# Re-timing of the attention schedule: placement of the C mixer, compressed-branch and output-transpose steps, and the rank of the B probability step

A Trainium2 kernel in raw Bass, reviewed for correctness before it was run.

## The reference

~~~python
import math
import jax, jax.numpy as jnp
from jax import lax
import numpy as np
D_MODEL = 1024
BATCH = 1
SEQ = 256
DEPTH = 2
HEAD_DIM = 64
N_HEADS = 4
MIX_WIDTH = N_HEADS * HEAD_DIM
N_MIXERS = 4
ROPE_THETA = 500000.0
ROPE_FRACTION_DEN = 4
Q_BLOCK = 128
SPARSE_Q_BLOCK = 32
DIFF_DIM = HEAD_DIM // 2
MOBA_BLOCK = 256
MOBA_TOPK = 3
NSA_CMP_LEN = 32
NSA_CMP_STRIDE = 16
NSA_SLC_BLOCK = 64
NSA_TOPN = 16
NSA_WINDOW = 512
NSA_KV_DIM = HEAD_DIM
FFN_HIDDEN = -(-8 * D_MODEL // (3 * 256)) * 256
NEG_INF = -1e30
BIG = 1e30
RMS_EPS = 1e-6
IN_SPLITS = (MIX_WIDTH,) * 10 + (NSA_KV_DIM,) * 6 + (3 * N_HEADS,)
IN_COLS = sum(IN_SPLITS)
kernel_name = "hybrid_gated_sparse_attention_trunk"
def _rms_norm(x, g):
    xf = x.astype(jnp.float32)
    y = xf * lax.rsqrt(jnp.mean(xf * xf, axis=-1, keepdims=True) + RMS_EPS)
    return (y * g.astype(jnp.float32)).astype(x.dtype)
def _rope(x, pos):
    d = x.shape[-1]
    r = d // ROPE_FRACTION_DEN
    half = r // 2
    inv = ROPE_THETA ** (-jnp.arange(half, dtype=jnp.float32) * 2.0 / r)
    ang = pos.astype(jnp.float32)[:, None] * inv[None, :]
    cos, sin = jnp.cos(ang), jnp.sin(ang)
    xf = x.astype(jnp.float32)
    x1, x2 = xf[..., :half], xf[..., half:r]
    out = jnp.concatenate([x1 * cos - x2 * sin, x2 * cos + x1 * sin, xf[..., r:]], axis=-1)
    return out.astype(x.dtype)
def _heads(t):
    b, s, _ = t.shape
    return t.reshape(b, s, N_HEADS, -1).transpose(0, 2, 1, 3)
def _merge_heads(o):
    b, h, s, d = o.shape
    return o.transpose(0, 2, 1, 3).reshape(b, s, h * d)
def _masked_softmax(s, mask):
    s = jnp.where(mask, s.astype(jnp.float32), NEG_INF)
    m = jnp.max(s, axis=-1, keepdims=True)
    e = jnp.where(mask, jnp.exp(s - m), 0.0)
    return e / jnp.maximum(jnp.sum(e, axis=-1, keepdims=True), 1e-30)
def _sweep(fn, seq, blk):
    return lax.map(fn, jnp.arange(seq // blk, dtype=jnp.int32) * blk)
def _unblock(y):
    n, b, h, c, d = y.shape
    return jnp.transpose(y, (1, 2, 0, 3, 4)).reshape(b, h, n * c, d)
def _stick_breaking(q, k, v):
    b, h, s, d = q.shape
    scale = 1.0 / math.sqrt(d)
    kpos = jnp.arange(s, dtype=jnp.int32)
    def blk(c0):
        qb = lax.dynamic_slice_in_dim(q, c0, Q_BLOCK, axis=2)
        z = jnp.einsum('bhqd,bhkd->bhqk', qb, k).astype(jnp.float32) * scale
        qpos = c0 + jnp.arange(Q_BLOCK, dtype=jnp.int32)
        mask = kpos[None, :] < qpos[:, None]
        log1m = jnp.where(mask, jax.nn.log_sigmoid(-z), 0.0)
        between = lax.cumsum(log1m, axis=3, reverse=True) - log1m
        a = jnp.where(mask, jnp.exp(jax.nn.log_sigmoid(z) + between), 0.0)
        return jnp.einsum('bhqk,bhkd->bhqd', a.astype(v.dtype), v)
    return _unblock(_sweep(blk, s, Q_BLOCK))
def _diff_attention(q1, q2, k1, k2, v, lam):
    b, h, s, d = q1.shape
    scale = 1.0 / math.sqrt(d)
    kpos = jnp.arange(s, dtype=jnp.int32)
    def blk(c0):
        qpos = c0 + jnp.arange(Q_BLOCK, dtype=jnp.int32)
        mask = kpos[None, :] <= qpos[:, None]
        q1b = lax.dynamic_slice_in_dim(q1, c0, Q_BLOCK, axis=2)
        q2b = lax.dynamic_slice_in_dim(q2, c0, Q_BLOCK, axis=2)
        p1 = _masked_softmax(jnp.einsum('bhqd,bhkd->bhqk', q1b, k1).astype(jnp.float32) * scale, mask)
        p2 = _masked_softmax(jnp.einsum('bhqd,bhkd->bhqk', q2b, k2).astype(jnp.float32) * scale, mask)
        p = p1 - lam * p2
        return jnp.einsum('bhqk,bhkd->bhqd', p.astype(v.dtype), v)
    return _unblock(_sweep(blk, s, Q_BLOCK))
def _moba(q, k, v):
    b, h, s, d = q.shape
    scale = 1.0 / math.sqrt(d)
    nb = -(-s // MOBA_BLOCK)
    pad = nb * MOBA_BLOCK - s
    kb = jnp.pad(k, ((0, 0), (0, 0), (0, pad), (0, 0))).reshape(b, h, nb, MOBA_BLOCK, d)
    vb = jnp.pad(v, ((0, 0), (0, 0), (0, pad), (0, 0))).reshape(b, h, nb, MOBA_BLOCK, d)
    kmean = jnp.mean(kb.astype(jnp.float32), axis=3).astype(k.dtype)
    ksel = min(MOBA_TOPK, nb - 1)
    bi = jnp.arange(b)[:, None, None, None]
    hi = jnp.arange(h)[None, :, None, None]
    blk_ids = jnp.arange(nb, dtype=jnp.int32)
    off = jnp.arange(MOBA_BLOCK, dtype=jnp.int32)
    L = MOBA_BLOCK
    C = SPARSE_Q_BLOCK
    def blk(c0):
        qb = lax.dynamic_slice_in_dim(q, c0, C, axis=2)
        qpos = c0 + jnp.arange(C, dtype=jnp.int32)
        ob = c0 // MOBA_BLOCK
        k_own = lax.dynamic_index_in_dim(kb, ob, axis=2, keepdims=False)
        v_own = lax.dynamic_index_in_dim(vb, ob, axis=2, keepdims=False)
        s_own = jnp.einsum('bhqd,bhkd->bhqk', qb, k_own).astype(jnp.float32) * scale
        m_own = jnp.broadcast_to((ob * MOBA_BLOCK + off)[None, :] <= qpos[:, None], s_own.shape)
        if ksel == 0:
            p_own = _masked_softmax(s_own, m_own).astype(v.dtype)
            return jnp.einsum('bhqk,bhkd->bhqd', p_own, v_own)
        gate = jnp.einsum('bhqd,bhnd->bhqn', qb, kmean).astype(jnp.float32)
        gate = jnp.where(blk_ids < ob, gate, NEG_INF)
        _, idx = lax.top_k(gate, ksel)
        valid = idx < ob
        k_sel = kb[bi, hi, idx]
        v_sel = vb[bi, hi, idx]
        s_sel = jnp.einsum('bhqd,bhqnkd->bhqnk', qb, k_sel).astype(jnp.float32) * scale
        m_sel = jnp.broadcast_to(valid[..., None], s_sel.shape)
        sc = jnp.concatenate([s_sel.reshape(b, h, C, ksel * L), s_own], axis=-1)
        mk = jnp.concatenate([m_sel.reshape(b, h, C, ksel * L), m_own], axis=-1)
        p = _masked_softmax(sc, mk).astype(v.dtype)
        p_sel = p[..., :ksel * L].reshape(b, h, C, ksel, L)
        p_own = p[..., ksel * L:]
        return (jnp.einsum('bhqnk,bhqnkd->bhqd', p_sel, v_sel)
                + jnp.einsum('bhqk,bhkd->bhqd', p_own, v_own))
    return _unblock(_sweep(blk, s, C))
def _nsa(q, kc_tok, vc_tok, ks, vs, kw, vw, gates, kn_g, cmp_pe, cmp_w):
    b, h, s, d = q.shape
    scale = 1.0 / math.sqrt(d)
    pos = jnp.arange(s, dtype=jnp.int32)
    C = SPARSE_Q_BLOCK
    nc = (s - NSA_CMP_LEN) // NSA_CMP_STRIDE + 1
    cstart = NSA_CMP_STRIDE * jnp.arange(nc, dtype=jnp.int32)
    widx = cstart[:, None] + jnp.arange(NSA_CMP_LEN, dtype=jnp.int32)[None, :]
    cmp_end = cstart + (NSA_CMP_LEN - 1)
    def compress(t, pe, w):
        blocks = t[:, widx] + pe
        return blocks.reshape(b, nc, NSA_CMP_LEN * d) @ w
    kc = _rope(_rms_norm(compress(kc_tok, cmp_pe[0], cmp_w[0]), kn_g[0]), cmp_end)
    vc = compress(vc_tok, cmp_pe[1], cmp_w[1])
    ns = s // NSA_SLC_BLOCK
    ntop = min(NSA_TOPN, ns)
    ks = _rope(_rms_norm(ks, kn_g[1]), pos)
    ksb = ks.reshape(b, ns, NSA_SLC_BLOCK, d)
    vsb = vs.reshape(b, ns, NSA_SLC_BLOCK, d)
    sstart = NSA_SLC_BLOCK * jnp.arange(ns, dtype=jnp.int32)
    overlap = jnp.clip(jnp.minimum(cstart[:, None] + NSA_CMP_LEN, sstart[None, :] + NSA_SLC_BLOCK)
                       - jnp.maximum(cstart[:, None], sstart[None, :]), 0, None)
    cmp_to_slc = overlap.astype(jnp.float32) / NSA_CMP_STRIDE
    slc_ids = jnp.arange(ns, dtype=jnp.int32)
    slc_off = jnp.arange(NSA_SLC_BLOCK, dtype=jnp.int32)
    bi = jnp.arange(b)[:, None, None]
    kw = _rope(_rms_norm(kw, kn_g[2]), pos)
    kw_pad = jnp.pad(kw, ((0, 0), (NSA_WINDOW, 0), (0, 0)))
    vw_pad = jnp.pad(vw, ((0, 0), (NSA_WINDOW, 0), (0, 0)))
    woff = jnp.arange(NSA_WINDOW + C, dtype=jnp.int32)
    def blk(c0):
        qb = lax.dynamic_slice_in_dim(q, c0, C, axis=2)
        qpos = c0 + jnp.arange(C, dtype=jnp.int32)
        s_c = jnp.einsum('bhqd,bnd->bhqn', qb, kc).astype(jnp.float32) * scale
        p_c = _masked_softmax(s_c, cmp_end[None, :] <= qpos[:, None])
        o_c = jnp.einsum('bhqn,bnd->bhqd', p_c.astype(vc.dtype), vc)
        imp = jnp.einsum('bhqn,nj->bqj', p_c, cmp_to_slc)
        cur = qpos // NSA_SLC_BLOCK
        forced = ((slc_ids[None, :] == 0) | (slc_ids[None, :] == cur[:, None])
                  | (slc_ids[None, :] == cur[:, None] - 1))
        allowed = slc_ids[None, :] <= cur[:, None]
        score = jnp.where(allowed, jnp.where(forced, BIG, imp), NEG_INF)
        _, idx = lax.top_k(score, ntop)
        k_sel = ksb[bi, idx]
        v_sel = vsb[bi, idx]
        kpos_sel = idx[..., None] * NSA_SLC_BLOCK + slc_off
        m_s = (kpos_sel <= qpos[None, :, None, None]).reshape(b, 1, C, ntop * NSA_SLC_BLOCK)
        s_s = jnp.einsum('bhqd,bqnkd->bhqnk', qb, k_sel).astype(jnp.float32) * scale
        p_s = _masked_softmax(s_s.reshape(b, h, C, ntop * NSA_SLC_BLOCK), m_s)
        p_s = p_s.reshape(b, h, C, ntop, NSA_SLC_BLOCK).astype(v_sel.dtype)
        o_s = jnp.einsum('bhqnk,bqnkd->bhqd', p_s, v_sel)
        kwb = lax.dynamic_slice_in_dim(kw_pad, c0, NSA_WINDOW + C, axis=1)
        vwb = lax.dynamic_slice_in_dim(vw_pad, c0, NSA_WINDOW + C, axis=1)
        kp = c0 - NSA_WINDOW + woff
        m_w = ((kp[None, :] <= qpos[:, None]) & (kp[None, :] > qpos[:, None] - NSA_WINDOW)
               & (kp[None, :] >= 0))
        s_w = jnp.einsum('bhqd,bkd->bhqk', qb, kwb).astype(jnp.float32) * scale
        o_w = jnp.einsum('bhqk,bkd->bhqd', _masked_softmax(s_w, m_w).astype(vwb.dtype), vwb)
        return (o_c, o_s, o_w)
    o_c, o_s, o_w = _sweep(blk, s, C)
    return gates[0] * _unblock(o_c) + gates[1] * _unblock(o_s) + gates[2] * _unblock(o_w)
def setup_inputs(seed: int = 0) -> dict:
    key = jax.random.key(seed)
    ks = jax.random.split(key, 21)
    D, L = D_MODEL, DEPTH
    def nrm(k, shape, scale):
        return jax.random.normal(k, shape, jnp.float32) * scale
    def gain(k, shape):
        return 1.0 + nrm(k, shape, 0.05)
    return {
        "x": nrm(ks[0], (BATCH, SEQ, D), 1.0),
        "attn_norm_g": gain(ks[1], (L, D)),
        "w_in": nrm(ks[2], (L, D, IN_COLS), D ** -0.5),
        "diff_qn_g": gain(ks[3], (L, DIFF_DIM)),
        "diff_kn_g": gain(ks[4], (L, DIFF_DIM)),
        "diff_lam": nrm(ks[5], (L, 4, DIFF_DIM), 0.1),
        "diff_subln_g": gain(ks[6], (L, HEAD_DIM)),
        "moba_qn_g": gain(ks[7], (L, HEAD_DIM)),
        "moba_kn_g": gain(ks[8], (L, HEAD_DIM)),
        "nsa_qn_g": gain(ks[9], (L, HEAD_DIM)),
        "nsa_kn_g": gain(ks[10], (L, 3, NSA_KV_DIM)),
        "nsa_cmp_pe": nrm(ks[11], (L, 2, NSA_CMP_LEN, NSA_KV_DIM), 0.1),
        "nsa_cmp_w": nrm(ks[12], (L, 2, NSA_CMP_LEN * NSA_KV_DIM, NSA_KV_DIM), (NSA_CMP_LEN * NSA_KV_DIM) ** -0.5),
        "w_gate": nrm(ks[13], (L, N_MIXERS, D, D), D ** -0.5),
        "b_gate": nrm(ks[14], (L, N_MIXERS, D), 0.01),
        "w_branch": nrm(ks[15], (L, N_MIXERS, MIX_WIDTH, D), MIX_WIDTH ** -0.5),
        "w_out": nrm(ks[16], (L, D, D), D ** -0.5),
        "ffn_norm_g": gain(ks[17], (L, D)),
        "w_ffn_gate": nrm(ks[18], (L, D, FFN_HIDDEN), D ** -0.5),
        "w_ffn_up": nrm(ks[19], (L, D, FFN_HIDDEN), D ** -0.5),
        "w_ffn_down": nrm(ks[20], (L, FFN_HIDDEN, D), FFN_HIDDEN ** -0.5),
    }
def reference(x, attn_norm_g, w_in, diff_qn_g, diff_kn_g, diff_lam, diff_subln_g,
              moba_qn_g, moba_kn_g, nsa_qn_g, nsa_kn_g, nsa_cmp_pe, nsa_cmp_w,
              w_gate, b_gate, w_branch, w_out, ffn_norm_g, w_ffn_gate, w_ffn_up, w_ffn_down):
    b, s, _ = x.shape
    pos = jnp.arange(s, dtype=jnp.int32)
    split_at = [int(o) for o in np.cumsum(IN_SPLITS)[:-1]]
    for l in range(DEPTH):
        xn = _rms_norm(x, attn_norm_g[l])
        (sb_q, sb_k, sb_v, df_q, df_k, df_v, mb_q, mb_k, mb_v, ns_q,
         ns_kc, ns_vc, ns_ks, ns_vs, ns_kw, ns_vw, ns_g) = jnp.split(xn @ w_in[l], split_at, axis=-1)
        o_a = _stick_breaking(_heads(sb_q), _heads(sb_k), _heads(sb_v))
        lam_init = 0.8 - 0.6 * math.exp(-0.3 * l)
        dq = df_q.reshape(b, s, N_HEADS, 2, DIFF_DIM).transpose(3, 0, 2, 1, 4)
        dk = df_k.reshape(b, s, N_HEADS, 2, DIFF_DIM).transpose(3, 0, 2, 1, 4)
        dq = _rope(_rms_norm(dq, diff_qn_g[l]), pos)
        dk = _rope(_rms_norm(dk, diff_kn_g[l]), pos)
        lp = diff_lam[l].astype(jnp.float32)
        lam = jnp.exp(jnp.sum(lp[0] * lp[1])) - jnp.exp(jnp.sum(lp[2] * lp[3])) + lam_init
        o_b = _diff_attention(dq[0], dq[1], dk[0], dk[1], _heads(df_v), lam)
        o_b = _rms_norm(o_b, diff_subln_g[l]) * (1.0 - lam_init)
        mq = _rope(_rms_norm(_heads(mb_q), moba_qn_g[l]), pos)
        mk = _rope(_rms_norm(_heads(mb_k), moba_kn_g[l]), pos)
        o_c = _moba(mq, mk, _heads(mb_v))
        nq = _rope(_rms_norm(_heads(ns_q), nsa_qn_g[l]), pos)
        g_nsa = jax.nn.sigmoid(ns_g).reshape(b, s, 3, N_HEADS).transpose(2, 0, 3, 1)[..., None]
        o_d = _nsa(nq, ns_kc, ns_vc, ns_ks, ns_vs, ns_kw, ns_vw, g_nsa,
                   nsa_kn_g[l], nsa_cmp_pe[l], nsa_cmp_w[l])
        merged = None
        for i, o in enumerate((o_a, o_b, o_c, o_d)):
            g = jax.nn.sigmoid(xn @ w_gate[l, i] + b_gate[l, i])
            term = g * (_merge_heads(o) @ w_branch[l, i])
            merged = term if merged is None else merged + term
        x = x + merged @ w_out[l]
        hn = _rms_norm(x, ffn_norm_g[l])
        x = x + (jax.nn.silu(hn @ w_ffn_gate[l]) * (hn @ w_ffn_up[l])) @ w_ffn_down[l]
    return x
_drawn_inputs = setup_inputs
def setup_inputs(seed=0):
    import zlib
    import numpy as np
    out = dict(_drawn_inputs(seed))
    spreads = {}
    factors = {'moba_qn_g': 8.0, 'moba_kn_g': 8.0, 'nsa_qn_g': 6.484, 'nsa_kn_g': 7.597, 'b_gate': 8.0}
    for name, (base, spread) in spreads.items():
        noise = np.random.default_rng([zlib.crc32(name.encode()), seed]).standard_normal(out[name].shape)
        drawn = base * np.exp(spread * noise) if base else spread * noise
        out[name] = __import__('jax').numpy.asarray(drawn.astype(out[name].dtype))
    for name, factor in factors.items():
        out[name] = (out[name] * factor).astype(out[name].dtype)
    return out
~~~

## The kernel before

This version passed the check below.

Parts that the change does not touch are left out, as marked.

~~~python
import math
from contextlib import ExitStack
import numpy as np
from concourse import mybir
ALU = mybir.AluOpType
ACT = mybir.ActivationFunctionType
AX = mybir.AxisListType
F32 = mybir.dt.float32
F32R = mybir.dt.float32r
BF16 = mybir.dt.bfloat16
U16 = mybir.dt.uint16
P = 128
SEQ, D_MODEL, DEPTH = 256, 1024, 2
NT = SEQ // P
KT = D_MODEL // P
H, HD = 4, 64
MIX = H * HD
DD = HD // 2
IN_COLS = 10 * MIX + 6 * HD + 3 * H
FFN = 2816
FC = 256
NC = 512
CMP_LEN, CMP_STRIDE, NCMP = 32, 16, 15
EPS = 1e-6
NEG = -1e30
SBQ, SBV, DFQ, DFK, DFV, MBQ, MBK, MBV, NSQ = (MIX * i for i in (0, 2, 3, 4, 5, 6, 7, 8, 9))
NKC = 10 * MIX
NKS, NVS, NKW, NVW, NGT = (NKC + HD * i for i in (2, 3, 4, 5, 6))
G_DQ, G_DK, G_MQ, G_MK, G_NQ, G_KC, G_KS, G_KW, G_SUB = 0, 32, 64, 128, 192, 256, 320, 384, 448
C_ID, C_RS, C_R32, C_R64, C_CM, C_CZ, C_RC, C_REP, C_MK, C_END = 0, 128, 512, 544, 608, 640, 672, 704, 832, 1216
N_IN, N_GATE, N_FFN, N_DOWN = -(-IN_COLS // NC), 8, FFN // FC, FFN // P // 2
CHUNKS = ([("in", g, q) for g in range(N_IN) for q in range(4)]
          + [("gate", g, q) for g in range(N_GATE) for q in range(4)]
          + [("branch", i, c) for c in range(2) for i in range(4)]
          + [("out", q, c) for q, c in ((0, 0), (1, 0), (0, 1), (2, 0), (3, 0), (1, 1), (2, 1), (3, 1))]
          + [("ffn", j, q) for half in range(2) for j in range(2) for q in (2 * half, 2 * half + 1)]
          + [("ffn", j, q) for j in range(2, N_FFN) for q in range(4)]
          + [("down", j, c) for c in range(2) for j in range(N_DOWN)])
NCH = len(CHUNKS)
POOL_ADDS = (1, 0), (2, 0), (3, 0), (1, 1), (2, 1)
U_GATE, U_BR, U_OUT, U_FFN, U_DOWN = (next(n for n, c in enumerate(CHUNKS) if c[0] == k)
                                      for k in ("gate", "branch", "out", "ffn", "down"))
RESULTS = ([("proj", g) for g in range(N_IN)] + [("zg", g) for g in range(N_GATE)]
           + [("merge", (i, c)) for c in range(2) for i in range(4)] + [("xadd", ("out", c)) for c in range(2)]
           + [("act", j) for j in range(N_FFN)] + [("xadd", ("down", c)) for c in range(2)])
def bank_pair(l, step):
    return 2 * ((l * len(RESULTS) + RESULTS.index(step)) % 2)
EARLY = (-4, -3)
WARM_UP = 12
RAW, WR, LEAD = 4, 4, 2
STATS_0 = 3
TURNS = [("A", 0), ("A", 1), ("B", 0), ("B", 1), ("C", 0), ("C", 1), ("D", 0), ("D", 1), ("D", 2), ("D", 3)]
TURN_P = (21, 22, 32, 40, 43, 47, 52, 53, 55, 56)
TURN_AT = {33: "C", 41: "D"} | {CHUNKS.index(("ffn", j, 3)) + 9: j for j in range(N_FFN)}
def in_cols(g):
    return min(NC, IN_COLS - g * NC)
PLAN = {
    "stats": 1, "stats_f": 3, "lambda": 15, "x": (0, 0, 1, 2), "f": (-2, -1, 2, 3), "m": (-1, -1, 2, 3),
    "sig": (49, 53, 57, 57), "o": (23, 45, 48, 58), "subln": 40, "prep": (13, 18, 25), "ngate": 25, "Aq": 6,
    "Ak": 7, "Asm": (9, 9), "ssig": 10, "sscan": (11, 12), "smul": (12, 13),
    "Apdeal": (13, 13), "brs": 14, "Apjoin": (18, 19), "Apv": (22, 22), "Bq": 21, "Bk": 21,
    "Bsm": (22, 22, 30, 30), "Bp": (22, 25, 30, 32), "Bpdeal": (25, 33), "Bpjoin": (29, 36), "Bpv": (30, 30, 38, 38), "Bo": 39,
    "Cdeal": 24, "Cjoin": 30, "Csm": (35, 35), "Cp": (35, 38), "Cpdeal": (36, 39), "Cpjoin": (41, 45), "Cpv": (46, 46), "Dc": 27,
    "cbuild": 29, "ck": 30, "cks": 33, "kcprep": 34, "kct": 38, "cr": 35, "cs": 40, "cp": 40,
    "cpt": 43, "cpv": 51, "Ddeal": 33, "Djoin": 36, "Dsm": (42, 42, 46, 46), "Dp": (42, 42, 46, 47),
    "Dpdeal": (43, 43, 47, 48), "Dpjoin": (49, 50, 53, 54), "Dpv": (52, 52, 57, 57),
}
PAIRS = {"A": 2, "B": 4, "C": 2, "D": 4}
def own_transpose(step):
    return step[0] != "pair" or step[1][0] != "o" or step[1][1] == 1
def out_step(mixer):
    return ("o", mixer) if mixer == "B" else ("pair", ("o", "ABCD".index(mixer)))
def maps_of(mixer, n):
    if mixer == "B":
        rows = [slice(64 * (n % 2) + 32 * i, 64 * (n % 2) + 32 * i + 32) for i in range(2)]
        return 1, [(r, n // 2, 2 + n // 2) for r in rows]
    rows = [slice(64 * i, 64 * i + 64) for i in range(2)]
    if mixer == "D":
        return 1, [(r, n // 2, 2 + n % 2) for r in rows]
    return 0, [(r, n, 2 + n) for r in rows]
RANK = {
    "x0": 0, "f0": 0, "m0": 0, "proj": 4, "zg": 4, "merge": 2, "xadd": 0.5, "act": 4,
    "split": 5, "Dp": 6, "cpv": 3.5, "sig": 4.5, "Cpv": 3, "cbuild": 1.5, "kct": 2,
    "x": 0.5, "Bpv": 4.5, "ck": 3.5, "cs": 3.5, "prep": 0.5, "Csm": 3, "Dpv": 4.5,
    "lambda": 2.5, "stats": 1.5, "subln": 6, "Bsm": 4, "ngate": 1.5, "Cp": 3.5, "kcprep": 2, "f": 4,
    "Bp": 5.5, "smul": 2, "Apdeal": 0.2, "Bpdeal": 0.2, "deal": 5,
}
def steps():
    at = {u: [] for u in range(NCH + 2)}
    def put(u, *step):
        at[u].append(step)
    for kp in range(KT // 2):
        put(PLAN["x"][kp], "pair", ("x", kp))
        put(U_FFN + PLAN["f"][kp], "pair", ("f", kp))
        put(U_OUT + PLAN["m"][kp], "pair", ("m", kp))
    put(PLAN["stats"], "stats", "x")
    put(U_FFN + PLAN["stats_f"], "stats", "f")
    for g in range(N_IN):
        put(4 * g + 4, "proj", g)
    for name in ("Aq", "Ak", "Bq", "Bk", "Dc"):
        put(PLAN[name], "qk", name)
    for mixer in "CD":
        for kind in ("deal", "join"):
            put(PLAN[mixer + kind], kind, mixer)
    for mixer in "ABCD":
        if mixer != "A":
            put(PLAN["prep"]["BCD".index(mixer)], "prep", mixer)
        for n in range(PAIRS[mixer]):
            for kind in {"A": ("sm", "pdeal", "pjoin", "pv"), "B": ("sm", "p")}.get(mixer, ("sm", "p", "pdeal", "pjoin", "pv")):
                put(PLAN[mixer + kind][n], kind, (mixer, n))
        for n in range(2 if mixer == "B" else 0):
            for kind in ("pdeal", "pjoin"):
                put(PLAN["B" + kind][n], kind, ("B", n))
        for m in range(4 if mixer == "B" else 0):
            put(PLAN["Bpv"][m], "pv", ("B", m))
    put(PLAN["Bo"], "o", "B")
    for kp in range(KT // 2):
        put(PLAN["o"][kp], "pair", ("o", kp))
    for n in range(2):
        put(PLAN["sscan"][n], "sscan", n)
        put(PLAN["smul"][n], "smul", n)
    for kind in ("ssig", "brs", "lambda", "subln", "ngate", "cbuild", "ck", "cks", "kcprep", "kct", "cr", "cs", "cp", "cpt", "cpv"):
        put(PLAN[kind], kind, None)
    for g in range(N_GATE):
        put(U_GATE + 4 * g + 4, "zg", g)
    for i in range(4):
        put(PLAN["sig"][i], "sig", i)
        for c in range(2):
            put(U_BR + 4 * c + i + 1, "merge", (i, c))
    for c in range(2):
        put(CHUNKS.index(("out", 3, c)) + 1, "xadd", ("out", c))
        put(U_DOWN + N_DOWN * (c + 1), "xadd", ("down", c))
    for j in range(N_FFN):
        done = CHUNKS.index(("ffn", j, 3)) + 1
        for n, kind in ((0, "act"), (0, "hdeal"), (3, "hjoin"), (6, "split")):
            put(done + n, kind, j)
    return {u: sorted(s, key=rank) for u, s in at.items()}
def name_of(step):
    kind, a = step
    if kind == "pair":
        return a[0] if a[0] in "oh" or a[1] else a[0] + "0"
    if kind in ("sm", "p", "pv", "pdeal", "pjoin"):
        return a[0] + kind
    return kind
def rank(step):
    return RANK.get(name_of(step), 4)
STEPS = steps()
def steps_at(l, u):
    early = [("pair", ("x", kp)) for kp in range(2)]
    if u == NCH:
        return [(l, s) for s in STEPS[u]] if l == DEPTH - 1 else []
    now = STEPS[u]
    if l == 0:
        late = ("stats", "x")
        now = sorted([s for s in now if s != late] + [late] * (u == STATS_0), key=rank)
    todo = [(l, s) for s in now if not (l and s in early)]
    if l and u == 0:
        todo = [(l - 1, s) for s in STEPS[NCH]] + todo
    if l < DEPTH - 1:
        todo += [(l + 1, s) for kp, s in enumerate(early) if u == NCH + EARLY[kp]]
    return todo
ORDER = [s for u in range(NCH + 1) for s in STEPS[u]]
def keys(*kinds):
    return [s for s in ORDER if s[0] in kinds]
class Events:
    def __init__(self, sem, order, absent=0):
        self.sem, self.order, self.count, self.absent = sem, order, absent, absent
        self.place = {k: n for n, k in enumerate(order)}
    def at(self, layer, key):
        return layer * len(self.order) + self.place[key] + 1 - self.absent
    def now(self, key):
        assert self.order[self.count % len(self.order)] == key, (key, self.order[self.count % len(self.order)])
        self.count += 1
        return self.sem
TP, OB, S0, S1, IDLE = range(5)
def second(step):
    kind, a = step
    return kind == "sm" and a[1] % 2 == 1 and PLAN[a[0] + "sm"][a[1]] == PLAN[a[0] + "sm"][a[1] - 1]
SLOT = {s: u for u in range(NCH + 1) for s in STEPS[u]}
def result_at(u):
    kind, a, b = CHUNKS[u]
    return RESULTS.index({"in": ("proj", a), "gate": ("zg", a)}[kind])
IDLE_USES = [s for s in ORDER if second(s)]
IDLE_OF = {s: RESULTS[result_at(SLOT[s]) + 1] for s in IDLE_USES}
def banks_of(step):
    kind, a = step
    if second(step):
        return (IDLE,)
    if kind == "pair":
        if a[0] == "o":
            return (TP,) if a[1] == 1 else (OB,)
        return ((TP, S0, S1, OB)[a[1]],)
    if step == ("qk", "Bk"):
        return (S0,)
    if kind in ("qk", "kct", "cpt", "cr", "ck"):
        return (TP,)
    if kind == "sm":
        return (S0, S1)
    if kind == "cks":
        return (S0,)
    if kind in ("o", "cs"):
        return (OB,)
    return ()
def reader_of(step):
    kind, a = step
    by_dve = kind in ("pair", "sm", "cs", "cr", "o")
    return "dve" if by_dve else "act"
BANK_STEPS = [s for s in ORDER if banks_of(s)]
BANK_USES = {b: [s for s in BANK_STEPS if b in banks_of(s)] for b in range(4)}
def e_of(step):
    kind, a = step
    mixer, n = a
    first = 4 + 2 * n if mixer == "D" and n < 2 else 2 * (n % 2)
    return (first, first + 1), ("pdeal", (mixer, n // 2 if mixer == "B" else n))
E_STEPS = keys("sm")
def pt_slots(step):
    kind, a = step
    return 2 * (a[1] % 2), 2 * (a[1] % 2) + 1
PT_USES = [[s for s in keys("pjoin") if s[1][0] != "A" and slot in pt_slots(s)] for slot in range(4)]
def pv_step(s):
    return ("pv", ("B", 2 * s[1][1] + 1) if s[1][0] == "B" else s[1])
def trunk_kernel(nc, x, x_t, w_in, w_gate, w_branch, w_out, w_ffn, w_ffn_down,
                 norm_g, gains, lam, cmp_pe, cmp_w, b_gate, const, out):
    with ExitStack() as ctx:
        def sem(name):
            return ctx.enter_context(nc.semaphore(name))
        base = nc.sbuf_base + (-nc.sbuf_base) % 64
        top = [base]
        def place(name, shape, dt, at=None):
            size = int(np.prod(shape[1:])) * (2 if dt in (BF16, U16) else 4)
            offset = top[0] if at is None else at
            if at is None:
                top[0] += size + (-size) % 32
            return nc.alloc_sbuf_tensor_at(name, shape, dt, offset=offset)
        w_raw = place("w_raw", [P, RAW, 2, NC], F32)
        w_hi = place("w_hi", [P, WR, 2, NC], F32R)
        w_lo = place("w_lo", [P, WR, 2, NC], F32R)
        xs = place("xs", [P, NT, D_MODEL], F32)
        xt = place("xt", [P, KT, 2, SEQ], F32R)
        xt_hi, xt_lo = (xt[:, :, i, :] for i in range(2))
        ot_hi = place("ot_hi", [P, KT, SEQ], F32R)
        ot_lo = place("ot_lo", [P, KT, SEQ], F32R)
        big = top[0]
        proj = place("proj", [P, NT, IN_COLS], F32)
        zg = place("zg", [P, NT, 4, D_MODEL], F32)
        zg_at = big + NT * IN_COLS * 4
        zg_at += (-zg_at) % 32
        end_big = top[0]
        za = place("za", [P, 4, 384], F32, at=zg_at + 4 * D_MODEL)
        turn_at = {"p_halves": (zg_at + 16 * D_MODEL, big), "p_halves_t": (zg_at + 22 * D_MODEL, big + 4 * IN_COLS + 16)}
        p_halves, p_halves_t = ([place(f"{name}{2 * j + i}", [P, 2, 2, 384], U16, at=at + 12 * i * MIX)
                                 for j, at in enumerate(starts) for i in range(2)] for name, starts in turn_at.items())
        p_halves.append(place("p_halves_b", [P, 2, 2, 384], U16, at=zg_at + 24 * D_MODEL))
        p_halves_t.append(place("p_halves_t_b", [P, 2, 2, 384], U16, at=zg_at + 8 * D_MODEL))
        xt_raw = place("xt_raw", [P, KT, SEQ], F32, at=zg_at + 16 * D_MODEL)
        squares = place("squares", [P, NT, NC], F32, at=zg_at)
        halves_in = place("halves_in", [P, NT, 2, 2 * MIX], U16, at=zg_at + 12 * D_MODEL)
        halves_t = place("halves_t", [P, NT, 2, 4, P], U16, at=zg_at + 28 * D_MODEL)
        merged = place("merged", [P, NT, D_MODEL], F32, at=big)
        prod = place("prod", [P, NT, D_MODEL], F32, at=big + 4 * NT * D_MODEL)
        ht_hi = place("ht_hi", [P, FFN // P, SEQ], F32R, at=big)
# ... lines 262 to 278 left out
        qkt = [place(f"qkt{i}", [P, 4, SEQ], F32) for i in range(2)]
        kct = place("kct", [P, 2, 16], F32)
        kcvt = place("kcvt", [P, 2, SEQ], F32)
        eb = place("eb", [P, 4, 384], F32)
# ... lines 283 to 321 left out
        acc = [ctx.enter_context(nc.psum_tensor(f"acc{i}", [P, NC], F32)) for i in range(4)]
        att = ctx.enter_context(nc.psum_tensor("att", [P, 4, NC], F32))
# ... lines 324 to 349 left out
        s_warm = sem("zeros_ready")
        att_keys = [s for s in ORDER if (banks_of(s) and s[0] != "o" and own_transpose(s)) or s[0] in ("pv", "cpv")]
        att_done = Events(sem("att_done"), att_keys, absent=KT // 2)
        assert all(s[1][0] == "x" for s in att_keys[:KT // 2])
# ... lines 354 to 362 left out
        act_misc = Events(sem("scalar_small"), [s for s in ORDER if s[0] in (
            "stats", "lambda", "prep", "ngate", "kcprep", "cs", "sig", "sm", "ssig", "brs") and s != ("sm", ("A", 0)) and s != ("sm", ("A", 1))])
        dve_acc = Events(sem("acc_read_dve"), keys("zg", "merge", "xadd", "act"))
        dve_misc = Events(sem("vector_small"), [s for s in ORDER if s[0] in (
            "lambda", "prep", "ngate", "kcprep", "subln", "cbuild", "p", "smul", "cp")])
        dealt = Events(sem("halves_dealt"), keys("deal"))
        joined = Events(sem("qkt_joined"), keys("join"))
        s_turn = sem("halves_transposed")
# ... lines 371 to 374 left out
        merged_done = Events(sem("merged_done"), [("merge", (3, 1))])
        cs_max = Events(sem("cs_max_done"), keys("cs"))
        lam_sums = Events(sem("lambda_sums"), keys("lambda"))
        s_zc = sem("sticks_left")
# ... lines 379 to 382 left out
        s_phalf = sem("exponent_set")
        sub_sq = Events(sem("subln_squares"), keys("subln"))
        pool_done = Events(sem("gpsimd_done"), [s for s in ORDER if s[0] in (
            "stats", "prep", "kcprep", "subln") or (s[0] == "merge" and s[1] in POOL_ADDS)])
        def chunk(l, u):
            return l * NCH + u
# ... lines 389 to 433 left out
        def _(sp):
# ... lines 435 to 441 left out
            def turn(l, mixer):
                sp.wait_ge(dealt.sem, dealt.at(l, ("deal", mixer)))
                prev = previous(l, keys("join"), ("join", mixer))
                if prev:
# ... lines 446 to 474 left out
            for l in range(DEPTH):
                for u in range(NCH):
                    if u in TURN_P:
                        turn_p(l, TURNS[TURN_P.index(u)])
                    if u in TURN_AT:
                        (turn if TURN_AT[u] in ("C", "D") else turn_hid)(l, TURN_AT[u])
# ... lines 481 to 518 left out
        def _(pe):
# ... lines 520 to 535 left out
            def products(l, u):
# ... lines 537 to 542 left out
                N = width(u)
# ... lines 544 to 597 left out
            def pair(l, step):
# ... lines 599 to 607 left out
                if what == "o":
                    pe.wait_ge(pool_done.sem, pool_done.at(l, ("subln", None)))
                for k in range(2):
                    for t in range(NT):
# ... lines 612 to 616 left out
            def qk(l, step):
                name = step[1]
                bank_free(l, step)
                if name[0] == "A":
                    pe.wait_ge(proj_out.sem, proj_out.at(l, ("proj", 0)))
                    if l == 0:
                        pe.wait_ge(s_const, 16)
                elif name == "Dc":
                    pe.wait_ge(act_misc.sem, act_misc.at(l, ("ngate", None)))
                else:
                    pe.wait_ge(pool_done.sem, pool_done.at(l, ("prep", name[0])))
                c0 = {"Aq": SBQ, "Ak": SBQ + MIX, "Bq": DFQ, "Bk": DFK, "Cq": MBQ, "Ck": MBK,
                      "Dq": NSQ}.get(name)
                for m in range(2):
                    for t in range(NT):
                        if name == "Dk":
                            src = kdup[:, t, 2 * m:2 * m + 2, :]
                        elif name == "Dc":
                            src = kcdup[:, t, m, :, :]
                        else:
# ... lines 637 to 667 left out
            def transpose_cp(l, step):
                bank_free(l, step)
                pe.wait_ge(dve_misc.sem, dve_misc.at(l, ("cp", None)))
                for t in range(NT):
                    mm = pe.transpose(att[:, TP, t * P:(t + 1) * P], cpb[:, t, :, :], ident)
# ... lines 673 to 699 left out
            def compress(l, step):
                bank_free(l, step)
                pe.wait_ge(dve_misc.sem, dve_misc.at(l, ("cbuild", None)))
                pe.wait_ge(s_cw, 16 * (l + 1))
                for m in range(2):
# ... lines 705 to 714 left out
            for l in range(DEPTH):
                for u in range(NCH):
                    for ll, step in steps_at(l, u):
# ... lines 718 to 723 left out
                        elif kind == "sm":
                            scores(l, step)
                        elif kind == "cpt":
                            transpose_cp(l, step)
                        elif kind == "pv":
                            times_v(l, step)
                        elif kind == "ck":
                            compress(l, step)
                        elif kind == "cr":
                            bank_free(l, step)
                            pe.wait_ge(read_act.sem, read_act.at(l, ("ck", None)))
                            pe.matmul(att[:, TP, 0:HD], cst[:, C_REP:C_REP + P], vcs[:, :], start=True, stop=True
                                      ).then_inc(att_done.now(step), 1)
                        elif kind == "cks":
                            bank_free(l, step)
                            pe.wait_ge(read_act.sem, read_act.at(l, ("ck", None)))
                            pe.matmul(att[:, S0, 0:HD], cst[:, C_REP:C_REP + P], kpart[:, :], start=True, stop=True
                                      ).then_inc(att_done.now(step), 1)
                        elif kind == "kct":
                            bank_free(l, step)
                            pe.wait_ge(pool_done.sem, pool_done.at(l, ("kcprep", None)))
                            pe.matmul(att[:, TP, 0:16], kcs[:, :, :].rearrange("p m d -> p (m d)"), ident[:, 0:16],
                                      start=True, stop=True).then_inc(att_done.now(step), 1)
                        elif kind == "cs":
                            bank_free(l, step)
                            pe.wait_ge(read_act.sem, read_act.at(l, ("kct", None)))
                            pe.wait_ge(joined.sem, joined.at(l, ("join", "D")))
                            for t in range(NT):
                                for m in range(2):
                                    at = (2 * t + m) * 32
                                    mm = pe.matmul(att[:, OB, at:at + 32], qkt[1][:, m, t * P:(t + 1) * P],
                                                   kct[:, :, :].rearrange("p i n -> p (i n)"), start=True, stop=True)
                            mm.then_inc(att_done.now(step), 1)
                        elif kind == "cpv":
                            bank_free(l, out_step("D"))
                            pe.wait_ge(read_act.sem, read_act.at(l, ("cpt", None)))
                            pe.wait_ge(read_dve.sem, read_dve.at(l, ("cr", None)))
                            for n in range(2):
                                mm = pe.matmul(att[:, OB, n * SEQ:(n + 1) * SEQ], vblk[:, 2 * n:2 * n + 2, :], ptc[:, :, :],
# ... lines 763 to 766 left out
        def _(act):
            copy = ACT.Copy
            def split(n):
# ... lines 770 to 780 left out
                N = width(n % NCH)
# ... lines 782 to 805 left out
            def qk_copy(l, step):
                name = step[1]
                act.wait_ge(att_done.sem, att_done.at(l, step))
                if name == "Dc":
                    if l:
                        act.wait_ge(dve_misc.sem, dve_misc.at(l - 1, ("cbuild", None)))
                    act.activation(kcvt[:, :, :].rearrange("p m t -> p (m t)"), att[:, TP, :], copy
                                   ).then_inc(read_act.now(step), 1)
                    return
                m = 0 if name[1] == "q" else 2
                act.activation(qkt[name[0] in "BD"][:, m:m + 2, :].rearrange("p m t -> p (m t)"), att[:, banks_of(step)[0], :], copy,
                               scale=HD ** -0.5 if name == "Aq" else 1.0).then_inc(read_act.now(step), 1)
            def pt_free(l, step):
                slots = pt_slots(step)
# ... lines 820 to 835 left out
            def do(l, step):
                kind, a = step
                if kind == "proj":
# ... lines 839 to 841 left out
                    N = in_cols(a)
# ... lines 843 to 883 left out
                elif kind == "brs":
                    act.wait_ge(dve_misc.sem, dve_misc.at(l, ("prep", "B")))
                    n = NT * 2 * MIX // DD
                    if l == 0:
# ... lines 888 to 893 left out
                elif kind == "pjoin":
# ... lines 895 to 904 left out
                    ins.then_inc(pjoined.now(step), 1)
                elif kind == "cpt":
                    act.wait_ge(att_done.sem, att_done.at(l, step))
                    if l:
                        act.wait_ge(att_done.sem, att_done.at(l - 1, ("cpv", None)))
                    act.activation(ptc[:, :, :].rearrange("p t q -> p (t q)"), att[:, TP, 0:SEQ], copy
                                   ).then_inc(read_act.now(step), 1)
                elif kind == "prep":
                    act.wait_ge(proj_out.sem, proj_out.at(l, ("proj", {"B": 2, "C": 3, "D": 5}[a])))
                    if a != "B":
                        act.wait_ge(dve_misc.sem, dve_misc.at(l, ("prep", {"C": "B", "D": "C"}[a])))
                    if a == "D":
                        for m, c in ((0, NKS), (1, NKS), (2, NKW), (3, NKW)):
# ... lines 918 to 923 left out
                    else:
                        c0 = DFQ if a == "B" else MBQ
                        act.activation(squares[:, :, :], proj[:, :, c0:c0 + 2 * MIX], ACT.Square
                                       ).then_inc(act_misc.now(step), 1)
                elif kind == "ngate":
                    act.activation(ng.rearrange("p (t g) -> p t g", t=NT), proj[:, :, NGT:NGT + 3 * H], ACT.Exp,
                                   scale=-1.0)
# ... lines 931 to 933 left out
                    ins.then_inc(act_misc.now(step), 1)
                elif kind == "ck":
                    act.wait_ge(att_done.sem, att_done.at(l, step))
                    act.activation(kv[:, :], att[:, TP, 0:2 * HD], copy).then_inc(read_act.now(step), 1)
                elif kind == "cks":
                    act.wait_ge(att_done.sem, att_done.at(l, step))
                    if l == 0:
# ... lines 941 to 943 left out
                    ins.then_inc(read_act.now(step), 1)
                elif kind == "kcprep":
                    act.wait_ge(read_act.sem, read_act.at(l, ("cks", None)))
                    act.activation(kcsq[:, :, :], kcs[0:16, :, :], ACT.Square).then_inc(act_misc.now(step), 1)
                elif kind == "kct":
                    act.wait_ge(att_done.sem, att_done.at(l, step))
                    for i in range(2):
                        r = slice(i * HD, (i + 1) * HD)
                        ins = act.activation(kct[r, i, :], att[r, TP, 0:16], copy)
                    ins.then_inc(read_act.now(step), 1)
                elif kind == "cs":
                    act.wait_ge(cs_max.sem, cs_max.at(l, step))
                    act.activation(csc[:, :, :, :].rearrange("p t h n -> p (t h n)"),
                                   csc[:, :, :, :].rearrange("p t h n -> p (t h n)"), ACT.Exp, scale=HD ** -0.5
                                   ).then_inc(act_misc.now(step), 1)
                elif kind == "sig":
                    act.wait_ge(dve_acc.sem, dve_acc.at(l, ("zg", 2 * a + 1)))
                    act.activation(zg[:, :, a, :], zg[:, :, a, :], ACT.Sigmoid).then_inc(act_misc.now(step), 1)
# ... lines 962 to 981 left out
        def _(dve):
# ... lines 983 to 987 left out
            def split(n):
# ... lines 989 to 991 left out
                N = width(n % NCH)
# ... lines 993 to 1011 left out
            dve.memset(cpb[:, :, :, :], 0.0).then_inc(s_init, 1)
            dve.memset(kct[:, :, :], 0.0).then_inc(s_init, 1)
            dve.memset(kcs[:, :, :], 0.0).then_inc(s_init, 1)
            dve.memset(epsb[:, :], EPS).then_inc(s_init, 1)
            dve.wait_ge(s_init, 6)
            def do(l, step):
# ... lines 1018 to 1028 left out
                elif kind == "merge":
                    i, c = a
                    dve.wait_ge(s_ch, chunk(l, U_BR + 4 * c + i + 1))
                    dve.wait_ge(act_misc.sem, act_misc.at(l, ("sig", i)))
                    cols, half_ = slice(c * NC, (c + 1) * NC), slice((i % 2) * NC, (i % 2 + 1) * NC)
                    before = {(2, 1): (2, 0), (3, 0): (1, 0), (3, 1): (1, 1)}.get(a)
# ... lines 1035 to 1077 left out
                elif kind == "lambda":
# ... lines 1079 to 1085 left out
                    dve.tensor_scalar(nlam, nlam, -lam_init(l), None, ALU.add).then_inc(dve_misc.now(step), 1)
                elif kind == "prep":
                    dve.wait_ge(act_misc.sem, act_misc.at(l, step))
                    d = DD if a == "B" else HD
# ... lines 1090 to 1092 left out
                    elif l or a == "D":
                        dve.wait_ge(pool_done.sem, pool_done.at(l - (a == "B"), ("prep", "D" if a == "B" else "C")))
                    dve.tensor_reduce(ss[:, 0:n], squares[:, :, :].rearrange("p t (u d) -> p (t u) d", d=d),
                                      AX.X, ALU.add).then_inc(dve_misc.now(step), 1)
                elif kind == "kcprep":
                    dve.wait_ge(act_misc.sem, act_misc.at(l, step))
                    dve.tensor_reduce(kcss, kcsq[:, :, :], AX.X, ALU.add).then_inc(dve_misc.now(step), 1)
                elif kind == "subln":
                    dve.wait_ge(sub_sq.sem, sub_sq.at(l, step))
                    dve.tensor_reduce(obss, osq[:, :, :].rearrange("p t (h d) -> p (t h) d", d=HD),
# ... lines 1103 to 1114 left out
                elif kind == "sscan":
# ... lines 1116 to 1119 left out
                    settled(ins)
                elif kind == "smul":
                    dve.wait_ge(act_misc.sem, act_misc.at(l, ("ssig", None)))
                    h = slice(2 * a, 2 * a + 2)
# ... lines 1124 to 1168 left out
                elif kind == "o":
                    dve.wait_ge(att_done.sem, att_done.at(l, ("pv", (a, H - 1))))
                    dve.wait_ge(dve_misc.sem, dve_misc.at(l, ("p", (a, PAIRS[a] - 1))))
                    dve.tensor_tensor(osb[:, :, :].rearrange("p t (h d) -> p t h d", d=HD),
                                      att[:, OB, :].rearrange("p (t h d) -> p t h d", t=NT, d=HD),
                                      row_b.unsqueeze(3).to_broadcast([P, NT, H, HD]), ALU.mult
                                      ).then_inc(read_dve.now(step), 1)
                elif kind == "ngate":
                    dve.wait_ge(act_misc.sem, act_misc.at(l, step))
                    settled(dve.tensor_scalar(ng, ng, 1.0, None, ALU.add))
                    dve.reciprocal(ng, ng).then_inc(dve_misc.now(step), 1)
                elif kind == "cbuild":
                    dve.wait_ge(read_act.sem, read_act.at(l, ("qk", "Dc")))
                    kv = kcvt[:, :, :].rearrange("p m (n j) -> p m j n", j=CMP_STRIDE)
                    for half_ in range(2):
# ... lines 1184 to 1187 left out
                    ins.then_inc(dve_misc.now(step), 1)
                elif kind == "cr":
                    dve.wait_ge(att_done.sem, att_done.at(l, step))
                    for h in range(H):
                        r = slice(32 * h, 32 * h + 32)
                        ins = dve.tensor_copy(vblk[r, h, :], att[r, TP, 0:HD])
                    ins.then_inc(read_dve.now(step), 1)
                elif kind == "cs":
                    dve.wait_ge(att_done.sem, att_done.at(l, step))
                    sc = att[:, OB, 0:NT * 64].rearrange("p (t h n) -> p t h n", t=NT, h=H)
# ... lines 1198 to 1204 left out
                    dve.tensor_tensor(flat, flat, cmx.unsqueeze(2).to_broadcast([P, 8, 16]), ALU.subtract
                                      ).then_inc(cs_max.now(step), 1)
                elif kind == "cp":
                    dve.wait_ge(act_misc.sem, act_misc.at(l, ("cs", None)))
                    flat = csc[:, :, :, :].rearrange("p t h n -> p (t h) n")
                    settled(dve.tensor_tensor(csc[:, :, :, :], csc[:, :, :, :],
# ... lines 1211 to 1236 left out
        def _(pool):
# ... lines 1238 to 1245 left out
            def rotate(v, table, r, buf):
# ... lines 1247 to 1252 left out
                return pool.tensor_tensor(v[..., 0:r], a, b, ALU.add)
            def prep(v, rr, gains_, d, rope_):
                u = v.shape[2]
                settled(pool.tensor_tensor(v, v, rr.unsqueeze(3).to_broadcast([P, NT, u, d]), ALU.mult))
# ... lines 1257 to 1272 left out
            for l in range(DEPTH):
                for u in range(NCH):
                    for step in STEPS[u]:
                        kind, a = step
                        if kind == "stats":
                            pool.wait_ge(act_misc.sem, act_misc.at(l, step))
                            rsqrt(xr[a], xss, D_MODEL, half[:, 0:NT]).then_inc(pool_done.now(step), 1)
                        elif kind == "prep":
                            pool.wait_ge(dve_misc.sem, dve_misc.at(l, step))
                            pool.wait_ge(s_small, 48 * (l + 1))
# ... lines 1283 to 1290 left out
                            if a == "D":
                                v = proj[:, :, NSQ:NSQ + MIX].rearrange("p t (u d) -> p t u d", d=HD)
                                settled(prep(v, rr[:, :, 0:H], (G_NQ,), HD, rope64))
                                ins = prep(kdup[:, :, :, :], rr[:, :, H:2 * H], (G_KS, G_KW), HD, rope64)
                            else:
                                c0 = DFQ if a == "B" else MBQ
                                v = proj[:, :, c0:c0 + 2 * MIX].rearrange("p t (u d) -> p t u d", d=d)
                                ins = prep(v, rr, (G_DQ, G_DK) if a == "B" else (G_MQ, G_MK), d,
                                           rope32 if a == "B" else rope64)
                            ins.then_inc(pool_done.now(step), 1)
                            pool.wait_ge(pool_done.sem, pool_done.at(l, step))
                        elif kind == "deal":
                            if a == "C":
                                srcs = [(proj[:, :, MBQ:MBQ + 2 * MIX], 0, 2 * MIX)]
# ... lines 1305 to 1312 left out
                        elif kind == "pdeal":
                            k = TURNS.index(a)
                            if a[0] == "A":
                                pool.wait_ge(dve_misc.sem, dve_misc.at(l, ("smul", a[1])))
                            else:
                                pool.wait_ge(dve_misc.sem, dve_misc.at(l, ("p", ("B", 2 * a[1] + 1) if a[0] == "B" else a)))
# ... lines 1319 to 1330 left out
                        elif kind == "join":
# ... lines 1332 to 1338 left out
                            ins.then_inc(joined.now(step), 1)
                        elif kind == "kcprep":
                            pool.wait_ge(dve_misc.sem, dve_misc.at(l, step))
                            settled(rsqrt(kcr, kcss, HD, half[0:16, 0:2]))
# ... lines 1343 to 1349 left out
                            pool.wait_ge(pool_done.sem, pool_done.at(l, step))
                        elif kind == "subln":
                            pool.wait_ge(read_dve.sem, read_dve.at(l, ("o", "B")))
                            if l:
# ... lines 1354 to 1417 left out
def kernel(x, attn_norm_g, w_in, diff_qn_g, diff_kn_g, diff_lam, diff_subln_g, moba_qn_g, moba_kn_g,
# ... lines 1419 to 1422 left out
    L = DEPTH
# ... lines 1424 to 1441 left out
    for name, a in arrays.items():
        a = arr(a)
        feeds[f"in_{name}"] = a
        args[name] = nc.dram_tensor(f"in_{name}", a.shape, mybir.dt.from_np(a.dtype), kind="ExternalInput").ap()
    out = nc.dram_tensor("out_x", (1, SEQ, D_MODEL), F32, kind="ExternalOutput").ap()
# ... lines 1447 to 1450 left out
~~~

## The change

The change moves the C mixer's score, probability, deal and join steps two slots later or less, with matching moves for its SP transpose turn, `cs`, `cp`, `cpt`, `subln` and the second output transpose. `cbuild` goes one slot earlier. The rank of `Bp` drops so that B's probability work runs ahead of the rank-4 accumulator evacuations in the same slot. The `Events` targets of the moved steps derive from `ORDER`, so the tables alone are edited to spread vector-engine load and shorten the path to the branch products.

~~~diff
--- before.py
+++ after.py
@@ -49,21 +49,21 @@
 WARM_UP = 12
 RAW, WR, LEAD = 4, 4, 2
 STATS_0 = 3
 TURNS = [("A", 0), ("A", 1), ("B", 0), ("B", 1), ("C", 0), ("C", 1), ("D", 0), ("D", 1), ("D", 2), ("D", 3)]
-TURN_P = (21, 22, 32, 40, 43, 47, 52, 53, 55, 56)
+TURN_P = (21, 22, 32, 40, 44, 47, 52, 53, 55, 56)
 TURN_AT = {33: "C", 41: "D"} | {CHUNKS.index(("ffn", j, 3)) + 9: j for j in range(N_FFN)}
 def in_cols(g):
     return min(NC, IN_COLS - g * NC)
 PLAN = {
     "stats": 1, "stats_f": 3, "lambda": 15, "x": (0, 0, 1, 2), "f": (-2, -1, 2, 3), "m": (-1, -1, 2, 3),
-    "sig": (49, 53, 57, 57), "o": (23, 45, 48, 58), "subln": 40, "prep": (13, 18, 25), "ngate": 25, "Aq": 6,
+    "sig": (49, 53, 57, 57), "o": (23, 46, 48, 58), "subln": 41, "prep": (13, 18, 25), "ngate": 25, "Aq": 6,
     "Ak": 7, "Asm": (9, 9), "ssig": 10, "sscan": (11, 12), "smul": (12, 13),
     "Apdeal": (13, 13), "brs": 14, "Apjoin": (18, 19), "Apv": (22, 22), "Bq": 21, "Bk": 21,
     "Bsm": (22, 22, 30, 30), "Bp": (22, 25, 30, 32), "Bpdeal": (25, 33), "Bpjoin": (29, 36), "Bpv": (30, 30, 38, 38), "Bo": 39,
-    "Cdeal": 24, "Cjoin": 30, "Csm": (35, 35), "Cp": (35, 38), "Cpdeal": (36, 39), "Cpjoin": (41, 45), "Cpv": (46, 46), "Dc": 27,
-    "cbuild": 29, "ck": 30, "cks": 33, "kcprep": 34, "kct": 38, "cr": 35, "cs": 40, "cp": 40,
-    "cpt": 43, "cpv": 51, "Ddeal": 33, "Djoin": 36, "Dsm": (42, 42, 46, 46), "Dp": (42, 42, 46, 47),
+    "Cdeal": 24, "Cjoin": 30, "Csm": (37, 37), "Cp": (37, 40), "Cpdeal": (38, 41), "Cpjoin": (43, 45), "Cpv": (46, 46), "Dc": 27,
+    "cbuild": 28, "ck": 30, "cks": 33, "kcprep": 34, "kct": 38, "cr": 35, "cs": 41, "cp": 41,
+    "cpt": 44, "cpv": 51, "Ddeal": 33, "Djoin": 36, "Dsm": (42, 42, 46, 46), "Dp": (42, 42, 46, 47),
     "Dpdeal": (43, 43, 47, 48), "Dpjoin": (49, 50, 53, 54), "Dpv": (52, 52, 57, 57),
 }
 PAIRS = {"A": 2, "B": 4, "C": 2, "D": 4}
 def own_transpose(step):
@@ -82,9 +82,9 @@
     "x0": 0, "f0": 0, "m0": 0, "proj": 4, "zg": 4, "merge": 2, "xadd": 0.5, "act": 4,
     "split": 5, "Dp": 6, "cpv": 3.5, "sig": 4.5, "Cpv": 3, "cbuild": 1.5, "kct": 2,
     "x": 0.5, "Bpv": 4.5, "ck": 3.5, "cs": 3.5, "prep": 0.5, "Csm": 3, "Dpv": 4.5,
     "lambda": 2.5, "stats": 1.5, "subln": 6, "Bsm": 4, "ngate": 1.5, "Cp": 3.5, "kcprep": 2, "f": 4,
-    "Bp": 5.5, "smul": 2, "Apdeal": 0.2, "Bpdeal": 0.2, "deal": 5,
+    "Bp": 3.9, "smul": 2, "Apdeal": 0.2, "Bpdeal": 0.2, "deal": 5,
 }
 def steps():
     at = {u: [] for u in range(NCH + 2)}
     def put(u, *step):
~~~

## The check

The check is the build for the chip, then a run in the instruction-level simulator with its race detector on. The run must end, and the outputs must be finite and agree with the reference within bounds. The ways it can end:

A. it passes
B. a data race: two accesses to the same memory (SBUF, PSUM or DRAM) that nothing orders, a PSUM bank conflict among them
C. a semaphore race: a wait that different increments can meet, or an increment or clear that is not ordered with a wait and can change what the wait sees
D. deadlock or hang: instructions wait on each other for ever, whether the build finds the cycle, the simulator stops, or the run times out
E. NaN or inf turns up in an output or on the way
F. wrong values: finite, but they differ from the reference by more than the check allows
G. a read of memory that was never written or still holds another tile's data, or an access out of bounds
H. the build refuses the kernel: no space, an operand or instruction that the hardware rules do not allow, or a check of the builder such as low-precision accumulation
I. the chip stops the program with an error

## The review, before the run

The slot map from `CHUNKS` is: in 0–23, gate 24–55, branch 56–63, out 64–71, ffn 72–115, down 116–137. Each engine but SP walks the `STEPS[u]` lists, sorted by `rank`. `Events` targets follow `ORDER`, so a moved step changes its targets consistently. The asserts in `Events.now` check order only within one event. They do not check a producer against a consumer of a different kind on the same engine.

**C turns on SP.** The turn of (C,0) is at 44 and needs the pool's deal at 38, which needs `p` at 37. The load order is bounded by RAW=4 and LEAD=2, so SP at 44 sits near compute slot 38. Chunk 44 is not split until about slot 42, so there is no cycle. (C,1) has its deal at 41, its turn at 47 and its join at 45, which is also safe. Deal, turn and join order still equals `TURNS`.

**Idle accumulator bank.** `sm (C,1)` is now at 37, inside gate group 3, so `IDLE_OF` gives the pair of zg 4. The pair's last result, zg 2, is read at 36. Its next products start at chunk 40, with three slots in between. Safe.

**OB and TP banks.** OB is used by `o B` at 39, `cs` at 41 and C's `pv` at 46. TP is used by `kct` at 38, `cpt` at 44 and `o` pair 1 at 46. The order is the same as before. Safe.

**Dependencies of the other moves.**
- `Dc` 27 → `cbuild` 28 → `ck` 30 holds.
- `cs` (3.5) precedes `cp` (default 4) at 41, and `cpt` follows at 44.
- `o B` 39 → `subln` 41 → `o` pair 46 holds.

**zg overlay.** C's join at 43 still precedes zg 4 at 44. The buffer choice is not shown. The zg region named `p_halves_b` looks like B's, and B is joined by 36.

**C ranks.** `Csm` 3 precedes `Cp` 3.5 at slot 37. Safe.

**B ranks.** This is the place that deserves least trust. `"Bp": 3.9` now sits below `"Bsm": 4`. The plan puts both in the same slots: `"Bsm": (22, 22, 30, 30), "Bp": (22, 25, 30, 32)`. At 22 the old order was sm(B,0), sm(B,1), …, p(B,0). The new order puts p(B,0) first, because `sorted(s, key=rank)` compares 3.9 with 4. The same happens at 30 with p(B,2).

Both steps have work on the vector engine. `reader_of` gives `sm` to `"dve"`, so DVE takes the scores out of PSUM. `dve_misc` lists `"p"`, so DVE also forms the probabilities. Between the two lies ScalarE's exponential, counted in `act_misc`, whose list contains `"sm"` for everything except A.

The chain for head 0 is therefore PE scores → DVE `sm` → ACT `sm` → DVE `p`. In the new program DVE meets `p` first. It waits on `act_misc` for sm(B,0).

In layer 0, the `act_misc` increments before that step are stats, ssig, prep B, brs, lambda and prep C, which makes six. DVE needs seven. ACT supplies the seventh only after DVE's own `sm`, which is queued behind the wait.

The Trainium skill's "Trainium Architecture — The Big Picture" says each engine has its own instruction stream and engines meet only through semaphores. Nothing can move `sm` ahead of the blocked wait.

The stall spreads. DVE also runs part of the weight `split`, so PE runs out of split chunks and SP's loads stop. The bodies of DVE's `sm` and `p` are not shown. An escape would need ACT's exponential to be independent of DVE's read, or `p` not to wait for it. `reader_of` and the parallel `cs` → `cs_max` → ACT → `cp` chain speak against both.

This point comes in slot 22 of layer 0, before any other moved step runs, so it would fail first. Every other mixer keeps `sm` ahead of `p`: Csm 3 / Cp 3.5, and Dsm at the default 4 / Dp 6.

**Numerics and shapes.** No arithmetic, shape or dtype changes.

Chances: A 4%, B 2%, C 0.5%, D 91%, E 0.5%, F 0.5%, G 0.5%, H 0.5%, I 0.5%.

Forecast: D

## The result

The version deadlocked.

~~~text
DeadlockException: Deadlock detected!
simulate(): machine quiescent with 58 timeline(s) still parked — deadlock:
  core 0 I-1293: parked on DeviceAcquire { device: Engine { engine: PE, component: WAIT_STAGE }, role: OTHER, parts: DeviceParts { mask: 65535, mode: 0 } }
  core 0 I-1293: parked on SemWait { wait: SyncWait { sync_type: semaphore, id: 128, ant_name: Some("att_read_dve"), wait_mode: sem_ge_imm, wait_value: Some(8), wait_reg: None }, receive_overhead_ns: 29 }
  core 0 I-1294: parked on DeviceAcquire { device: Engine { engine: PE, component: WAIT_STAGE }, role: OTHER, parts: DeviceParts { mask: 65535, mode: 0 } }
  core 0 I-1295: parked on DeviceAcquire { device: Engine { engine: PE, component: WAIT_STAGE }, role: OTHER, parts: DeviceParts { mask: 65535, mode: 0 } }
  core 0 I-1296: parked on DeviceAcquire { device: Engine { engine: PE, component: WAIT_STAGE }, role: OTHER, parts: DeviceParts { mask: 65535, mode: 0 } }
  core 0 I-1297: parked on DeviceAcquire { device: Engine { engine: PE, component: WAIT_STAGE }, role: OTHER, parts: DeviceParts { mask: 65535, mode: 0 } }
  core 0 I-1298: parked on DeviceAcquire { device: Engine { engine: PE, component: WAIT_STAGE }, role: OTHER, parts: DeviceParts { mask: 65535, mode: 0 } }
  core 0 I-1299: parked on DeviceAcquire { device: Engine { engine: PE, component: WAIT_STAGE }, role: OTHER, parts: DeviceParts { mask: 65535, mode: 0 } }
  core 0 I-1300: parked on DeviceAcquire { device: Engine { engine: PE, component: WAIT_STAGE }, role: OTHER, parts: DeviceParts { mask: 65535, mode: 0 } }
  core 0 I-1312: parked on Dev
~~~

## The repair

A later version passed the same check. Against the failing version:

~~~diff
--- before.py
+++ after.py
@@ -73,23 +73,23 @@
 def maps_of(mixer, n):
     if mixer == "B":
         rows = [slice(64 * (n % 2) + 32 * i, 64 * (n % 2) + 32 * i + 32) for i in range(2)]
         return 1, [(r, n // 2, 2 + n // 2) for r in rows]
     rows = [slice(64 * i, 64 * i + 64) for i in range(2)]
     if mixer == "D":
         return 1, [(r, n // 2, 2 + n % 2) for r in rows]
     return 0, [(r, n, 2 + n) for r in rows]
 RANK = {
-    "x0": 0, "f0": 0, "m0": 0, "proj": 4, "zg": 4, "merge": 2, "xadd": 0.5, "act": 4,
+    "x0": 0, "f0": 0, "m0": 0, "proj": 4, "zg": 4.3, "merge": 2, "xadd": 0.5, "act": 4,
     "split": 5, "Dp": 6, "cpv": 3.5, "sig": 4.5, "Cpv": 3, "cbuild": 1.5, "kct": 2,
     "x": 0.5, "Bpv": 4.5, "ck": 3.5, "cs": 3.5, "prep": 0.5, "Csm": 3, "Dpv": 4.5,
     "lambda": 2.5, "stats": 1.5, "subln": 6, "Bsm": 4, "ngate": 1.5, "Cp": 3.5, "kcprep": 2, "f": 4,
-    "Bp": 3.9, "smul": 2, "Apdeal": 0.2, "Bpdeal": 0.2, "deal": 5,
+    "Bp": 4.2, "smul": 2, "Apdeal": 0.2, "Bpdeal": 0.2, "deal": 5,
 }
 def steps():
     at = {u: [] for u in range(NCH + 2)}
     def put(u, *step):
         at[u].append(step)
     for kp in range(KT // 2):
         put(PLAN["x"][kp], "pair", ("x", kp))
         put(U_FFN + PLAN["f"][kp], "pair", ("f", kp))
         put(U_OUT + PLAN["m"][kp], "pair", ("m", kp))
~~~

## Which parts matter

Each of these was run through the same check:

- only the part of the repair at lines 82 to 82 (from `"x0": 0, "f0": 0, "m0": 0, "proj": 4, "zg": 4, "merge": 2, "xadd": 0.5`) of the failing version: deadlocked, as before
- only the part of the repair at lines 86 to 86 (from `"Bp": 3.9, "smul": 2, "Apdeal": 0.2, "Bpdeal": 0.2, "deal": 5,`) of the failing version: passed the check

## Why

The fault is one entry of `RANK`: `"Bp": 3.9`, changed from 5.5. In the same table `"Bsm"` is 4. `PLAN` puts the two steps in the same slots at two places: `"Bsm": (22, 22, 30, 30), "Bp": (22, 25, 30, 32)`. `STEPS` sorts each slot by rank, so slot 22 now lists p(B,0) before sm(B,0) and sm(B,1). Slot 30 lists p(B,2) before sm(B,2) and sm(B,3). In slots 25 and 32 a p step shares the slot with no `sm`.

DVE walks that list in order and works on both kinds. `reader_of` gives `sm` to `"dve"`, and `dve_misc` counts `"p"`. ScalarE's share of `sm` lies between them and is counted in `act_misc`. Up to prep C, layer 0 gives `act_misc` six increments: stats, ssig, prep B, brs, lambda, prep C. The seventh is sm(B,0).

In DVE's code order, p(B,0) now comes first and its own read of the B scores comes later. DVE waits at p(B,0) for ScalarE's seventh increment. ScalarE waits at sm(B,0) for DVE's score read, which sits behind that wait in DVE's program. The bodies of `sm` and `p` and DVE's slot loop are left out, so these two waits and DVE's order are read from the tables and the event lists.

The tool shows PE parked on `att_read_dve` with `wait_value: Some(8)`. Suppose that semaphore counts every step for which `reader_of` gives `"dve"`, in `ORDER`, with the four layer-0 x pairs included. Then the values are 4 for the x pairs, 5 and 6 for A's `sm`, 7 for sm(B,0) and 8 for sm(B,1). DVE stands at 6.

sm(B,1) is the second `sm` of its slot, so it borrows the idle accumulator pair. `IDLE_OF` assigns that pair to the result after `proj` 5, which is `zg` 0. Its products start at chunk 24 and must wait until DVE has read sm(B,1). A PE wait for 8 fits this. The waiter is PE's first use of that pair after the scores. The holder is DVE's sm(B,1), still behind p(B,0) in DVE's program. The definition of `read_dve` is left out, so the count is consistent with the message but not proved by it.

The repair has two lines, and the partial runs separate them. `"Bp": 4.2` alone passes. It puts `p` after `Bsm` again, so each wait follows the work it depends on. It cures the cycle and does not merely quiet the check. In slot 30 `p` is still listed earlier than in the old version, ahead of `Bpv` at 4.5.

`"zg": 4.3` alone deadlocks as before, so it has nothing to do with the fault. The `zg` steps fall at 28, 32, 36 and every fourth slot up to 56, so neither slot 22 nor slot 30 holds one. With both lines in place it only lets p(B,3) run ahead of `zg` 1 at slot 32. Both orders at that slot passed.

The other edits (C's steps, `cbuild`, `cs`, `cp`, `cpt`, `subln`, the second output pair and the `TURN_P` entry) stay in both passing versions. They are not the cause.

The evidence does not settle which waits ScalarE and DVE were parked on, because the printed list is cut off after PE entries. It also does not show slot 30 failing by itself. That inversion has the same form, but on the reading above the run stops before it.

## On a chip

A chip would hang too. The Trainium skill's "Trainium Architecture — The Big Picture" says that each engine runs its own instruction stream and meets the others only through semaphores, so nothing could bring DVE's later `sm` ahead of its blocked `p`. "Debugging Trainium Hangs" names an unsatisfiable set of semaphore waits as a cause of hangs; no chip run is shown.

## The review in hindsight

The review was right. The deciding step was to compare the new rank with the rank of the step that shares its slot: "`sorted(s, key=rank)` compares 3.9 with 4", applied at slots 22 and 30. It then placed both steps on DVE with ScalarE's share between them, and counted six `act_misc` increments against the seventh that is needed. The run with the `Bp` line alone confirms that this ordering is the whole fault. The review also cleared the C, compressed-branch and turn moves, and both passing versions keep them.

One detail was off. For PE it foresaw only a shortage of split chunks: "PE runs out of split chunks". The message shows PE parked on `att_read_dve`. The review worked out `IDLE_OF` for sm (C,1) but not for sm(B,1). The same arithmetic there gives `zg` 0 as the next user of the idle pair, so a PE wait on DVE's read of sm(B,1) could have been named beforehand.

## What to carry to other kernels

When a priority table orders steps within a slot, list every pair of steps that share a slot and depend on each other, and check that the producer's rank is lower on each engine that runs both. Targets that follow the order automatically do not protect against an engine waiting ahead of its own later work. Here 3.9 against 4 deadlocked and 4.2 against 4 passed, so compare a changed rank with the default and with every neighbour it crosses.
